# A change to a kernel

A Trainium2 kernel in Tile. Each change is traced through the code before it is run; then its result is given, and at the end why.

## The inputs

From the reference program:

~~~python
D_MODEL = 1024
BATCH = 1
SEQ = 1024
DEPTH = 2
CTX_LEN = 256
GRID_W = 64
MLA_HEADS = 4
QK_NOPE = 64
QK_ROPE = 32
V_DIM = 64
Q_LORA = 256
KV_LORA = 128
ATTN_W = MLA_HEADS * V_DIM
Q_BLOCK = 128
ROPE_BASE = 10000.0
AXIS_DIM = QK_ROPE // 2
AXIS_FREQS = AXIS_DIM // 2
CONV_W = 256
CONV_K = 31
FOURIER_W = 256
FOURIER_GROUPS = 4
FOURIER_GDIM = FOURIER_W // FOURIER_GROUPS
SGU_W = 256
SGU_GROUPS = 4
SGU_GDIM = SGU_W // SGU_GROUPS
CHUNK = 128
MIX_W = ATTN_W + CONV_W + FOURIER_W + SGU_W
Q_OFF = 0
KV_OFF = Q_OFF + Q_LORA
ROPE_OFF = KV_OFF + KV_LORA
CONV_OFF = ROPE_OFF + QK_ROPE
FOUR_OFF = CONV_OFF + 2 * CONV_W
SGU_OFF = FOUR_OFF + FOURIER_W
GATE_OFF = SGU_OFF + 2 * SGU_W
IN_DIM = GATE_OFF + MIX_W
RMS_EPS = 1e-6
LN_EPS = 1e-5
DEPTH_2 = 1
MEM_LEN = 256
A_HEADS = 4
A_QK_DIM = 64
A_V_DIM = 2 * A_QK_DIM
B_HEADS = 4
B_HEAD_DIM = 64
DILATED_PATTERNS = ((128, 1), (512, 4), (2048, 16))
DILATED_BLK = 128
C_HEADS = 4
C_HEAD_DIM = 64
IDX_HEADS = 8
IDX_DIM = 64
def setup_inputs(seed=0):
    out = dict(first_inputs(seed))
    for name, value in second_inputs(seed + 1).items():
        if name != "x":
            out[name + "_2"] = value
    return out
def setup_inputs(seed=0):
    import zlib
    import numpy as np
    out = dict(_drawn_inputs(seed))
    spreads = {}
    factors = {'ctx': 8.0,
     'c_ctx': 3.421,
     'b_ada': 4.029,
     'norm_g': 5.925,
     'q_norm_g': 8.0,
     'w_uq': 3.15,
     'kv_norm_g': 8.0,
     'conv_b': 8.0,
     'conv_ln_g': 8.0,
     'conv_ln_b': 8.0,
     'b_pw': 8.0,
     'b_fourier': 8.0,
     'sgu_ln_g': 8.0,
     'sgu_ln_b': 8.0,
     'b_s': 2.747,
     'lam_q1_2': 6.112,
     'lam_k1_2': 5.173,
     'norm_mem_2': 5.234,
     'norm_memkv_2': 3.687,
     'conv_b_2': 11.74,
     'lam_q2_2': 4.678,
     'lam_k2_2': 3.669}
    for name, (base, spread) in spreads.items():
        noise = np.random.default_rng([zlib.crc32(name.encode()), seed]).standard_normal(out[name].shape)
        drawn = base * np.exp(spread * noise) if base else spread * noise
        out[name] = __import__('jax').numpy.asarray(drawn.astype(out[name].dtype))
    for name, factor in factors.items():
        out[name] = (out[name] * factor).astype(out[name].dtype)
    return out
~~~

## The kernel

This version passes the check below. Parts that the changes do not touch are left out, as marked.

~~~python
import math
from contextlib import ExitStack
import numpy as np
import concourse.bass as bass
import concourse.tile as tile
from concourse import mybir
F32 = mybir.dt.float32
F32R = mybir.dt.float32r
I32 = mybir.dt.int32
BF16 = mybir.dt.bfloat16
AF = mybir.ActivationFunctionType
ALU = mybir.AluOpType
# ... lines 13 to 27 left out
class Body:
    def __init__(self, ctx, tc, I, out, dbg=None):
        self.tc, self.nc, self.I, self.out, self.dbg = tc, tc.nc, I, out, dbg
        e = ctx.enter_context
        self.const = e(tc.tile_pool(name="const", bufs=1))
        self.pg = e(tc.tile_pool(name="pg", bufs=NPAGES))
# ... lines 34 to 40 stand in the diff
    def mm(self, out, a, b, start=True, stop=True):
        self.log.append(self.nc.tensor.matmul(out, a, b, start=start, stop=stop).ins)
    def tr(self, out, src, ident=None):
        self.log.append(self.nc.tensor.transpose(out, src, self.ident if ident is None else ident).ins)
    def load(self, dst, src, ahead=120):
# ... lines 46 to 54 left out
    def page(self, name, dt=F32):
        return self.pg.tile([128, 2048 if dt == BF16 else 1024], dt, name=name, tag="pg")
    def ring(self, name, tag, dt=F32):
        return self.pg.tile([128, 1024], dt, name=name, tag=tag, bufs=RAW if tag == "wr" else PARTS)
    def half(self, name, dt=F32, tag="half", bufs=4, n=512):
        return self.sm.tile([128, n], dt, name=name, tag=tag, bufs=bufs)
    def small(self, name, n=8):
        return self.sm.tile([128, n], F32, name=name, tag=f"s{n}", bufs=3 if n > 32 else 8)
    def bank(self, name, tag="b"):
        return self.ps.tile([128, 512], F32, name=name, tag=tag, bufs=2 if tag == "b" else 1)
    def bank2(self, name):
        return self.ps.tile([128, 1024], F32, name=name, tag="b2", bufs=2)
# ... lines 67 to 73 left out
    def tick(self, n=1):
        for _ in range(n):
            for b in self.back:
                if b:
                    i = b.pop(0)()
                    if i is not None:
                        self.after(i, 1)
    def flush(self):
# ... lines 82 to 87 stand in the diff
        (eng or self.lo_engine()).tensor_tensor(lo, src, hi.bitcast(F32), op=ALU.subtract)
    def plan(self, srcs, parts=True):
        for s in srcs:
            self.queue.append([s, parts, None, None, None])
    def _load(self):
# ... lines 93 to 99 left out
    def _part(self):
# ... lines 101 to 108 left out
        self.split(q[2], q[3], q[4])
    def take(self):
        i = self.taken
        self.taken += 1
        n = len(self.queue)
        while self.parted <= min(i + PARTS - 1, n - 1):
            if self.loaded <= self.parted:
                self._load()
            self._part()
        while self.loaded < min(i + PARTS - 1 + RAW, n):
            self._load()
        q = self.queue[i]
        return (q[3], q[4]) if q[1] else q[2]
    def mm3(self, out, pairs, first=True, last=True):
        mm = self.mm
        n = len(pairs)
        for i, ((ah, al), (bh, bl)) in enumerate(pairs):
            mm(out, al, bh, start=(first and i == 0), stop=False)
            mm(out, ah, bl, start=False, stop=False)
            mm(out, ah, bh, start=False, stop=(last and i == n - 1))
    def rsqrt(self, v, n):
        V = self.nc.vector
        yi = self.sm.tile([128, 24], I32, name="yi", tag="yi", bufs=8)[:, :n]
        t = self.small("nt", 24)[:, :n]
        V.tensor_scalar(yi, v.bitcast(I32), 1, None, op0=ALU.logical_shift_right)
        V.tensor_scalar(yi, yi, -1.0, float(0x5F3759DF), op0=ALU.mult, op1=ALU.add)
        y = yi.bitcast(F32)
        for _ in range(3):
# ... lines 137 to 140 left out
    def ln_stats(self, views):
        V = self.nc.vector
        n = len(views)
        mv = self.small("mv", 8)
        for i, v in enumerate(views):
# ... lines 146 to 149 left out
        ve = self.small("ve")
        V.tensor_scalar(ve[:, :n], m2[:, :n, 1], LN_EPS, None, op0=ALU.add)
        return [mv[:, 2 * i:2 * i + 1] for i in range(n)], self.rsqrt(ve[:, :n], n)
    def setup(self):
        nc, I, c = self.nc, self.I, self.const
        self.ident = c.tile([128, 128], F32, name="ident")
        nc.sync.dma_start(self.ident, I["k_ident"])
        self.ones = c.tile([128, 1], F32, name="ones")
        nc.gpsimd.memset(self.ones, 1.0)
# ... lines 159 to 164 left out
        for i in range(NV // 128):
            r = self.small("vrow", 128)
# ... lines 167 to 169 left out
    def clear(self, x):
        self.nc.gpsimd.tensor_copy(x, self.zero[0:x.shape[0]].to_broadcast(list(x.shape)))
    def new_sum(self):
        return [None]
    def add_square(self, s, x, scale=1.0, eng=None):
        w = x.shape[1]
        sq = self.page("sq")[:, :w]
        self.nc.scalar.activation(sq, x, AF.Square, scale=scale)
        if s[0] is None:
            s[0] = sq
        else:
            (eng or self.nc.vector).tensor_tensor(s[0], s[0], sq, op=ALU.add)
    def add_square_halves(self, s, x, scale=1.0):
        if s[0] is None:
            s[0] = self.page("ssum")
            self.nc.scalar.activation(s[0], x, AF.Square, scale=scale)
            return
        for c in (slice(0, 512), slice(512, 1024)):
            sq = self.half("sqh")
            self.nc.scalar.activation(sq, x[:, c], AF.Square, scale=scale)
            self.nc.vector.tensor_tensor(s[0][:, c], s[0][:, c], sq, op=ALU.add)
# ... lines 191 to 196 left out
    def token_sums(self, s, p, c0):
        n = s.shape[1] // 128
        for i in range(n):
            self.mm(p[:, c0 + i:c0 + i + 1], s[:, i * 128:(i + 1) * 128], self.ones)
    def rstd(self, sums, dims, eps=RMS_EPS):
        p = self.bank("pss")
        v = self.small("ms", 24)
        c = 0
        for s, d in zip(sums, dims):
            n = s.shape[1] // 128
            self.token_sums(s, p, c)
# ... lines 208 to 211 left out
    def spread(self, r, b):
        for i in range(r.shape[1]):
            self.tr(b[:, i * 128:(i + 1) * 128], r[:, i:i + 1].to_broadcast([128, 128]))
        return b
    def rows(self, r, name):
        t = self.page(name)
        self.nc.scalar.copy(t, self.spread(r, self.bank2("pR")))
        return t
    def h_new(self, ctx=False):
        if not ctx:
            return [(self.page("hh", F32R), self.page("hl", F32R)) for _ in range(8)]
        p = [(self.page("hch", F32R), self.page("hcl", F32R)) for _ in range(2)]
        return [tuple(x[:, (k % 4) * 256:(k % 4) * 256 + 256] for x in p[k // 4]) for k in range(8)]
    def normed(self, x, R, dst, scale, shift=None, eng=None):
        V, S = self.nc.vector, self.nc.scalar
# ... lines 227 to 229 left out
        if shift is None:
            V.scalar_tensor_tensor(t, x, scale, R, op0=ALU.mult, op1=ALU.mult)
        else:
            V.tensor_tensor(t, x, R, op=ALU.mult)
            self.turn = not self.turn
            if self.turn:
# ... lines 236 to 238 left out
        self.split(t, *dst, eng)
    def gemm_cm(self, *args, **kw):
        for r in self.gemm_steps(*args, **kw):
            pass
        return r
    def gemm_steps(self, W, h, name, ctx=None, tick=1, order=None):
        m = W[0].shape[2]
        ks = list(order or range(W[0].shape[1]))
        x = c = None
        outs = []
        if h is not None:
            x = self.bank2(name)[:m]
            outs += [(x[:, s], lambda k, s=s: (h[k][0][:, s], h[k][1][:, s]))
                     for s in (slice(0, 512), slice(512, 1024))]
        if ctx is not None:
            c = self.bank(name + "c", "c")[:m, :256]
            outs.append((c, lambda k: ctx[k]))
        for k in ks:
            hi, lo = W[0][:, k, :], W[1][:, k, :]
            for o, v in outs:
                self.mm(o, lo, v(k)[0], start=(k == ks[0]), stop=False)
            for o, v in outs:
                self.mm(o, hi, v(k)[1], start=False, stop=False)
            for o, v in outs:
                self.mm(o, hi, v(k)[0], start=False, stop=(k == ks[-1]))
            if k == ks[-1]:
                self.tick(tick)
            yield x, c
    def gemm_tm(self, out, Ws, h, i, first=True, last=True):
        pairs = []
        for hi, lo in Ws:
            for kk in range(hi.shape[1]):
                a = tuple(v[:, i * 128:(i + 1) * 128] for v in h[len(pairs)])
                pairs.append((a, (hi[:, kk, :], lo[:, kk, :])))
        self.mm3(out, pairs, first, last)
    @staticmethod
    def chunks(w, cols=None):
        v = w.rearrange("(k p) c -> p k c", p=128)
        cols = range(0, w.shape[1], 128) if cols is None else cols
        return [v[:, :, c:c + 128] for c in cols]
    def ada_setup(self):
        nc = self.nc
        r = self.small("crow", 128)[:16]
        nc.sync.dma_start(r, self.I["cc"])
        s = self.small("csil", 128)[:16]
# ... lines 284 to 286 left out
        t = self.small("cst", 16)
# ... lines 288 to 292 left out
        self.split(c, self.cst[:, :, 0:2], self.cst[:, :, 2:4], nc.vector)
# ... lines 294 to 298 left out
    def ada_half(self, l, g, d):
        nc = self.nc
        V = nc.vector
        acc = self.bank("padr")[:4]
        n = 0
        for j in range(4):
            for x in self.take():
                for k in range(2):
                    self.mm(acc, self.cst[:, 2 * j + k, :], x[:, k, :], start=(n == 0), stop=(n == 15))
                    n += 1
        rows = self.half("adarow")[:4]
        nc.scalar.copy(rows, acc)
# ... lines 311 to 314 left out
    def ada_columns(self, l, g, b, j, n):
        V = self.nc.vector
        o = self.ada[l][:, g, :, j:j + n]
        bias = self.col(l * 128 + V_ADA + g * 8 + j, n)[:, None, :].to_broadcast([128, 2, n])
        for r in range(b.shape[1]):
            V.tensor_tensor(o, b[:, r], o if r else bias, op=ALU.add)
        if g == 1:
            V.scalar_tensor_tensor(
                o, o, 1.0, self.col(l * 128 + V_NORM + j, n)[:, None, :].to_broadcast([128, 2, n]),
                op0=ALU.add, op1=ALU.mult)
    def ada_loads(self, g):
        w = self.I["w_ada"][0].rearrange("(k p) c -> p k c", p=128)
        tiles = []
        for k in range(8):
            t = self.page("wada")
            self.load(t, w[:, k, g * 1024:(g + 1) * 1024], 1)
            tiles.append(t)
        return tiles
    def ada_first(self, g, tiles, parts):
        n = 4 if parts else 2
        acc = [self.bank("padf", t)[:n] for t in "cd"]
        for k, t in enumerate(tiles):
            a, W = self.cst32[:, k, :], [t]
            if parts:
                a, W = self.cst[:, k, :], [self.ring("wah", "wh", F32R), self.ring("wal", "wl", F32R)]
                self.split(t, *W, self.nc.vector)
            for i, w in enumerate(W):
                for d in range(2):
                    self.mm(acc[d], a, w[:, d * 512:(d + 1) * 512], start=(k == 0 and i == 0),
                            stop=(k == 7 and i == len(W) - 1))
        rows = self.page("adarow")[:n]
        for d in range(2):
            self.nc.scalar.copy(rows[:, d * 512:(d + 1) * 512], acc[d])
# ... lines 348 to 357 left out
        I = self.I
# ... lines 359 to 383 left out
    def finish(self, i, y, yc):
        hi, lo = self.page("fyh", F32R), self.page("fyl", F32R)
        self.split(y, hi, lo)
# ... lines 387 to 404 left out
        nc, I = self.nc, self.I
# ... lines 406 to 411 left out
    def channel_transform(self, dch, wf):
# ... lines 413 to 415 left out
        A = []
# ... lines 417 to 425 left out
    def layer1(self, l, h, hc, ctx_out, A):
        nc, I = self.nc, self.I
        V, S, G = nc.vector, nc.scalar, nc.gpsimd
# ... lines 429 to 713 left out
    def mla_start(self, l, h, hc, ctx_out):
        I = self.I
        V, S, G = self.nc.vector, self.nc.scalar, self.nc.gpsimd
# ... lines 717 to 766 left out
    def mla(self, l, st, yg, ctx_out):
        nc, I = self.nc, self.I
        V, S, G = nc.vector, nc.scalar, nc.gpsimd
# ... lines 770 to 842 left out
        V.tensor_tensor(rc, pr, rc, op=ALU.mult)
        pw = qproj(3)
        V.tensor_tensor(rsn, pw, rsn, op=ALU.mult)
        G.tensor_tensor(rc, rc, rsn, op=ALU.add)
# ... lines 847 to 851 left out
        for hd in range(4):
# ... lines 853 to 863 left out
        def unit(hd, qv, both, yd):
# ... lines 865 to 874 left out
            for i in range(2):
                if both:
# ... lines 877 to 884 left out
                    S.activation(x, p, AF.Exp, scale=scale, bias=st[:, 4 + i:5 + i],
                                 accum_out=st[:, 6 + i:7 + i])
# ... lines 887 to 890 left out
                S.activation(c, c, AF.Exp, scale=scale, bias=st[:, 4 + i:5 + i],
                             accum_out=st[:, 8 + i:9 + i])
# ... lines 893 to 933 left out
        for hd in range(4):
# ... lines 935 to 945 left out
    def residual(self, y, yc, xsrc, gate, sums, each, order=range(8)):
        V = self.nc.vector
        xs = []
        for m in range(8):
            W = self.take()
# ... lines 951 to 971 left out
    def residual_parts(self, y, xsrc, gate, prior, each, scale, order=range(8)):
        V = self.nc.vector
        h = []
        for m in range(8):
            W = self.take()
# ... lines 977 to 979 left out
            p, _ = self.gemm_cm(W, y, "pres", order=order)
            if gate is None:
# ... lines 982 to 984 left out
            h.append(self.scaled(x, scale(m)))
            each(m, x)
        return h
    def norm_h(self, xs, r, scale, shift=None, between=lambda: None):
        R = self.rows(r[:, :8], "R")
        ctx = r.shape[1] > 8
        S = self.nc.scalar
        h, hc = self.h_new(), None
        if ctx:
            Rc = self.sm.tile([128, 256], F32, name="Rc", tag="avt", bufs=4)
            S.copy(Rc, self.spread(r[:, 8:10], self.bank("pRc", "c"))[:, :256])
# ... lines 996 to 1002 left out
    def to_cm(self, tiles, each):
        w = len(tiles) * 128
        for k in range(8):
            b = (self.bank2 if w > 512 else self.bank)("ptr")[:, :w]
            for i, x in enumerate(tiles):
                self.tr(b[:, i * 128:(i + 1) * 128], x[:, k * 128:(k + 1) * 128])
            each(k, b)
    def tile_sums(self, tiles, ss, j):
        for i, x in enumerate(tiles):
            self.nc.vector.tensor_tensor_reduce(j, x, x, scale=1.0, scalar=0.0, op0=ALU.mult,
                                                op1=ALU.add, accum_out=ss[:, i:i + 1])
    def first(self):
        nc, I = self.nc, self.I
        V, S = nc.vector, nc.scalar
# ... lines 1017 to 1024 left out
        A = self.channel_load(0)
        x0 = [self.dr.tile([1024, 1024], F32, name="x0"), self.dr.tile([256, 1024], F32, name="xc0")]
        ss = self.small("ss", 16)
        tiles = []
        for i in range(10):
# ... lines 1030 to 1032 left out
            tiles.append(t)
        xT = [self.page("xT") for _ in range(8)]
        xcT = [self.page("xcT") for _ in range(2)]
        sq = self.page("sq")
        wa = [self.ada_loads(0)]
        self.tile_sums(tiles, ss, sq)
        V.tensor_scalar(ss[:, :10], ss[:, :10], 1.0 / D, RMS_EPS, op0=ALU.mult, op1=ALU.add)
        r = self.rsqrt(ss[:, :10], 10)
        def put(k, b):
            S.copy(xT[k], b)
        def putc(k, b):
            S.copy(xcT[k // 4][:, (k % 4) * 256:(k % 4) * 256 + 256], b)
        self.to_cm(tiles[:8], put)
        wa.append(self.ada_loads(1))
        self.to_cm(tiles[8:], putc)
# ... lines 1048 to 1056 left out
        A = self.channel_transform(*A)
        self.second_setup()
        y, yc = self.layer1(0, h, hc, True, A)
        A = self.channel_load(1)
# ... lines 1061 to 1080 left out
        A = self.channel_transform(*A)
        y, _ = self.layer1(1, h, hc, False, A)
# ... lines 1083 to 1089 left out
        V.tensor_tensor(gg, self.col(W_FG, 8), self.col(W_MIX, 8), op=ALU.mult)
# ... lines 1091 to 1093 left out
        r2 = self.small("r2", 16)
        for i in range(2):
            self.token_sums(s[i][0], p, 8 * i)
        V.tensor_scalar(r2[:, 0:8], p[:, 0:8], 1.0 / D, RMS_EPS, op0=ALU.mult, op1=ALU.add)
        r = self.rsqrt(r2[:, 0:8], 8)
        m2 = self.small("m2", 16)
# ... lines 1100 to 1106 left out
    def second_setup(self):
# ... lines 1108 to 1111 left out
        for i in range(3):
            w = 384
            oh = self.half("oh")[:32, :w]
            nc.scalar.dma_start(oh, self.I["k_oh"][:, i * w:(i + 1) * w])
            ad = self.half("ad")[:12, :w]
            nc.scalar.dma_start(ad, self.I["k_badd"][:, i * w:(i + 1) * w])
            p = self.bank("pgd")[:12, :w]
            self.mm(p, rb, oh)
# ... lines 1120 to 1130 left out
    def scores(self, qs, kk, L, name, mask=None):
        n, w = self.cut(L)
        p = self.bank2(name)
        for c in range(n):
            o = p[:, c * 512:c * 512 + w]
            self.mm(o, qs, kk[1][:, c * w:(c + 1) * w], start=True, stop=False)
            self.mm(o, qs, kk[0][:, c * w:(c + 1) * w], start=False, stop=mask is None)
            if mask is not None:
                self.mm(o, self.far, mask[:, c * w:(c + 1) * w], start=False, stop=True)
        return p.rearrange("p (c w) -> p c w", w=512)[:, :n, :w]
    def lam(self):
        nc = self.nc
        V, S = nc.vector, nc.scalar
        t = self.half("lam")
        nc.scalar.dma_start(t[:, :256], self.rows_bcast(self.I["lam"], 0, 256))
        r = self.small("lamr")
        for i in range(2):
            V.tensor_tensor_reduce(t[:, 256:320], t[:, i * 128:i * 128 + 64],
                                   t[:, i * 128 + 64:i * 128 + 128], scale=1.0, scalar=0.0,
                                   op0=ALU.mult, op1=ALU.add, accum_out=r[:, i:i + 1])
# ... lines 1151 to 1154 left out
    def second_plan(self):
        I = self.I
# ... lines 1157 to 1160 left out
        self.plan(self.chunks(w, [c for c0, _, n, _ in self.QK for c in range(c0, c0 + n, 128)]))
# ... lines 1162 to 1167 left out
    def second(self, h, x2, r2):
        nc, I = self.nc, self.I
        V, S, G = nc.vector, nc.scalar, nc.gpsimd
        p, _ = self.gemm_cm(self.take(), h, "pik")
# ... lines 1172 to 1175 left out
        for e in range(2):
            r = slice(64 * e, 64 * e + 64)
            S.copy(ik[0][r], t[0:64])
# ... lines 1179 to 1181 left out
        S.copy(iwr[0:8], p[64:72])
# ... lines 1183 to 1188 left out
        rr = self.small("rr")
        V.tensor_tensor(rr, r2[:, 8:16], r2[:, 8:16], op=ALU.mult)
        V.tensor_tensor(iw, iw, rr[:, :, None].to_broadcast([128, 8, 8]), op=ALU.mult)
        iq = []
        for j in range(4):
            p, _ = self.gemm_cm(self.take(), h, "piq")
            for e in range(2):
                q = self.page("iq", F32R)
                r, o = slice(64 * e, 64 * e + 64), slice(64 - 64 * e, 128 - 64 * e)
                S.copy(q[r], p[r])
                V.tensor_tensor(q[o], p[r], q[r].bitcast(F32), op=ALU.subtract)
                iq.append(q)
        tri = self.small("tri", 128)
        nc.sync.dma_start(tri, I["k_tri"])
        place = {2: (0, 0), 4: (0, 384), 3: (1, 0), 5: (2, 0), 6: (3, 0), 7: (4, 0)}
        scp = [self.page("scr") for _ in range(5)]
        wide = [self.page("sel", BF16) for _ in range(4)]
        mplace = {7: (0, 0), 6: (0, 1024), 5: (1, 0), 4: (1, 768), 3: (1, 1408), 2: (2, 0)}
        cmask = {i: wide[a][:, o:o + 128 * (i + 1)] for i, (a, o) in mplace.items()}
        upto = wide[2][:, 384:1408]
        V.scalar_tensor_tensor(upto[:, :128], tri, 0.0, self.ident, op0=ALU.is_lt, op1=ALU.add)
        G.tensor_copy(upto[:, 128:], self.ones.to_broadcast([128, 896]))
        junk = [wide[3][:, e * 1024:(e + 1) * 1024] for e in range(2)]
        def select(i, act):
# ... lines 1213 to 1216 left out
            st = self.small("sel", 8)
# ... lines 1218 to 1220 left out
            def count(c, sub=False):
                if act and not sub:
                    return S.activation(J, x, AF.Sign, bias=c, accum_out=cnt)
                return V.tensor_scalar(junk[0][:, :L], x, c, 0.0, op0=ALU.is_ge, op1=ALU.add,
                                       accum_out=cnt)
            yield count(self.zero)
# ... lines 1227 to 1233 left out
            for k in range(30, -1, -1):
                yield count(st[:, 6:7])
# ... lines 1236 to 1242 left out
            if act:
                V.tensor_scalar(m, c, -1.0, None, op0=ALU.mult)
                V.scalar_tensor_tensor(v, m, 1.5 * 2.0 ** -24, m, op0=ALU.mult, op1=ALU.add)
                yield count(v, True)
# ... lines 1247 to 1254 left out
            yield V.tensor_scalar(junk[0][:, :L], x, v, 0.0, op0=ALU.is_gt, op1=ALU.add,
                                  accum_out=cnt)
            V.tensor_scalar(r, cnt, -1.0, 256.0, op0=ALU.mult, op1=ALU.add)
            for _ in range(REST):
                yield None
            et = self.half("et", BF16, n=1024)
            for a in range(0, i + 1, 4):
                n = min(4, i + 1 - a)
                b = self.bank("pet")
                for k in range(n):
                    self.tr(b[:, k * 128:(k + 1) * 128], eq[:, (a + k) * 128:(a + k + 1) * 128])
                S.copy(et[:, a * 128:(a + n) * 128], b[:, :n * 128])
# ... lines 1267 to 1273 stand in the diff
                            upto[:, o - 128 * k:e - 128 * k], start=(k == 0), stop=(k == e // 128 - 1))
                V.scalar_tensor_tensor(eq[:, a:e], p[:, :e - a], r, eq[:, a:e], op0=ALU.is_gt,
                                       op1=ALU.mult)
            yield V.scalar_tensor_tensor(cmask[i], x, v, eq, op0=ALU.is_lt, op1=ALU.add)
        qk = self.dr.tile([4096, 1024], F32, name="qk")
        qk2 = qk.rearrange("(e r) c -> r e c", e=2)
        vd = self.dr.tile([1024, 1024], F32, name="vd")
        jobs = [(r0 + j * 128, sc) for _, r0, n, sc in self.QK for j in range(n // 128)]
        def project(tick):
            r0, sc = jobs.pop(0)
            for p, _ in self.gemm_steps(self.take(), h, "pqk2", tick=tick):
                yield
            t, hi = self.page("qkt"), self.page("qkh", F32R)
            S.activation(t, p, AF.Copy, scale=sc)
            G.tensor_tensor(t, t, R2, op=ALU.mult)
            S.copy(hi, t)
            lo = t.bitcast(F32R)
            G.tensor_tensor(lo, t, hi.bitcast(F32), op=ALU.subtract)
            nc.sync.dma_start(qk2[r0:r0 + 128, 0, :], hi.bitcast(F32))
            nc.sync.dma_start(qk2[r0:r0 + 128, 1, :], t)
            yield
        for i in (7, 6, 5, 4, 3, 2):
# ... lines 1296 to 1301 left out
            for hd in range(8):
                next(job)
# ... lines 1304 to 1310 left out
            V.tensor_tensor(sc[:, L - 128:], sc[:, L - 128:], tri, op=ALU.add)
            act = i in ACT
            g = select(i, act)
            self.back[act].extend([lambda g=g: next(g)] * ((36 if act else 35) + REST))
            next(job)
# ... lines 1316 to 1322 stand in the diff
        def stack_q(row):
            q = self.page("qs", F32R)
            for e in range(2):
                self.load(q[64 * e:64 * e + 64].bitcast(F32), qk2[row:row + 64, e, :])
            return q
# ... lines 1328 to 1335 left out
        def ready_qk(hd):
# ... lines 1337 to 1343 left out
            if hd < 4:
                maps.append((stack_q(rows[1][0]), stack_k(rows[1][1], self.page)))
            return maps, strip
        def ready_v(hd):
            c0, n = (hd * 128, 128) if hd < 4 else (512 + (hd - 4) * 64, 64)
            raw = (self.page if n == 128 else self.half)("vraw")
            raw = raw.rearrange("p (t c) -> p t c", c=n)
            self.load(raw, vd.rearrange("(t p) c -> p t c", p=128)[:, :, c0:c0 + n])
            if n == 128:
                return lambda: raw
            return lambda: beside(raw, hd)
        def beside(raw, hd):
            v = self.page("v2", F32R).rearrange("p (t e c) -> p t e c", t=8, e=2)
            e = hd % 2
# ... lines 1358 to 1363 stand in the diff
                p = self.bank("pv2", "cd"[i // 2 % 2])
                for e in range(2):
                    self.gemm_tm(p[:, e * 256:(e + 1) * 256], W, h, i + e)
                self.tick(TK // 2)
                t = self.half("vt2")
                for e in range(2):
                    c = slice(e * 256, (e + 1) * 256)
                    S.activation(t[:, c], p[:, c], AF.Copy, scale=r2[:, 8 + i + e:9 + i + e])
# ... lines 1372 to 1379 stand in the diff
            n, w = self.cut(L)
            bias = strip[:, L - 1::-1] if L < 1024 else strip[:, ::-1]
            b3 = bias.rearrange("p (c w) -> p c w", w=w)
            st = self.small("cst")
            P = []
            for m, (q, kk) in enumerate(maps):
                p = self.scores(q[:, i * 128:(i + 1) * 128], kk, L, "psc",
                                mask[i] if mask is not None and i >= 2 else None)
                t = self.page("P")[:, :L]
                V.tensor_tensor_reduce(t.rearrange("p (c w) -> p c w", w=w), p, b3, scale=1.0,
                                       scalar=3e38, op0=ALU.add, op1=ALU.min,
                                       accum_out=st[:, m:m + 1])
                S.activation(t, t, AF.Exp, scale=-1.0, bias=st[:, m:m + 1],
                             accum_out=st[:, 2 + m:3 + m])
                P.append(t)
            return P, st
        both = []
        def pav(i):
            if not both:
                both.append(self.bank("pav", "d"))
            return both[0][:, i % 2 * 256:i % 2 * 256 + 256]
        def unit_a(data, i, o, hs):
            P, st = weights(data, i, None)
            V.tensor_copy(hs[:, i:i + 1], st[:, 2:3])
# ... lines 1404 to 1406 left out
            yield
            pt = self.page("pth")
            for a in range(0, i + 1, 4):
                n = min(4, i + 1 - a)
                pb = self.bank("ppt")
                for k in range(n):
                    self.tr(pb[:, k * 128:(k + 1) * 128], P[0][:, (a + k) * 128:(a + k + 1) * 128])
                S.copy(pt[:, a * 128:(a + n) * 128], pb[:, :n * 128])
            po = pav(i)
# ... lines 1416 to 1427 stand in the diff
            Ps = []
            for i in (2 * b, 2 * b + 1):
                P, st = weights(data, i, mask)
                V.tensor_copy(hs[:, 2 * i + e:2 * i + e + 1], st[:, 2:3])
                Ps.append(P[0])
            yield
            pt = []
            for a in range(0, nk, 4):
# ... lines 1436 to 1438 left out
                for d in range(2):
                    pb = self.bank("ppt")
                    for k in range(kn):
                        none = a + k > 2 * b + d
                        self.tr(pb[:, k * 128:(k + 1) * 128], self.zero.to_broadcast([128, 128]) if none else
                                Ps[d][:, (a + k) * 128:(a + k + 1) * 128])
                    self.split(pb.rearrange("p (k c) -> p k c", c=128)[:, :kn, :],
                               *(x[:, :kn, d * 128:(d + 1) * 128] for x in p3), V)
                pt += [tuple(x[:, k, :] for x in p3) for k in range(kn)]
            po = pav(b)
            for k, (ph, pl) in enumerate(pt):
                v = data[2][:, k]
                self.mm(po, v, pl, start=(k == 0), stop=False)
                self.mm(po, v, ph, start=False, stop=(k == nk - 1))
            r, z = slice(64 * e, 64 * e + 64), slice(64 - 64 * e, 128 - 64 * e)
            t = self.sm.tile([128, 256], F32, name="avt", tag="avt", bufs=4)
            S.copy(t[r], po[z])
            V.tensor_tensor(o[r, b * 256:(b + 1) * 256], po[r], t[r], op=ALU.add)
            yield
        y = []
        yd = [self.dr.tile([1024, 1024], F32, name=f"yd{i}") for i in range(2)]
        def to_y(o):
            t = (self.page("yh", F32R), self.page("yl", F32R))
            self.split(o, *t, G)
            j = len(y)
            y.append(t)
            if j < 7:
# ... lines 1466 to 1488 stand in the diff
                    c = (4 * g + i) * 128
# ... lines 1490 to 1496 stand in the diff
            work += [(hd, i, i == order[0], i == order[-1]) for i in order]
        acc, open_, ends = {}, [], []
        def second_half():
# ... lines 1500 to 1506 stand in the diff
                if hd + 1 < 12:
                    data[hd + 1] = ready_qk(hd + 1) + (ready_v(hd + 1),)
                if hd < 4 or hd % 2 == 0:
                    acc[hd] = (self.page("oA"), self.small("hs", 16))
                else:
                    acc[hd] = acc[hd - 1]
            o, hs = acc[hd]
            if hd < 4:
                u = unit_a(data[hd], i, o, hs)
            else:
                u = unit_bc(data[hd], cmask if hd >= 8 else None, i, o, hd % 2, hs)
            self.tick(TA)
# ... lines 1519 to 1521 left out
            if step >= KV0 and (step - KV0) % KV == 0:
                next(kv, None)
            next(u)
            open_.append((hd, u, last))
            if len(open_) > (LA_A if hd < 4 else LA_BC):
# ... lines 1527 to 1547 stand in the diff
        up, dn = self.chunks(I["w_up"]), I["w_down"].rearrange("(f p) c -> p f c", p=128)
        for f in range(22):
            self.plan([up[f], up[22 + f]] + ([dn[:, f - 1:f, :]] if f else []))
        self.plan([dn[:, 21:22, :]])
        x3 = self.dr.tile([1024, 1024], F32, name="x3")
# ... lines 1553 to 1564 left out
        y = self.memory(h, mem, r)
# ... lines 1566 to 1569 left out
    def memory_kv(self):
        nc, I = self.nc, self.I
        V, S = nc.vector, nc.scalar
        kd = [self.dr.tile([1024, 256], F32, name=f"mk{i}") for i in range(2)]
        vd = [self.dr.tile([256, 1024], F32, name=f"mv{i}") for i in range(2)]
        yield kd, vd
        tiles = []
        for i in range(2):
            t = self.page("mem")
# ... lines 1579 to 1585 stand in the diff
            V.tensor_scalar(t, t, r[:, i:i + 1], None, op0=ALU.mult)
        mT = self.h_new(True)
        def put(k, b):
            hi, lo = mT[k]
            S.activation(hi, b, AF.Copy, scale=self.col(W_MKV + k))
            V.scalar_tensor_tensor(lo, b, self.col(W_MKV + k), hi.bitcast(F32), op0=ALU.mult,
# ... lines 1592 to 1601 stand in the diff
                nc.sync.dma_start(kd[i][m * 128:(m + 1) * 128, :],
# ... lines 1603 to 1619 stand in the diff
        kd, vd = mem
        kT, vm = [], []
        for i in range(2):
            kT.append([self.page("mk", F32R) for _ in range(2)])
            vm.append([self.page("mv", F32R) for _ in range(2)])
            for j in range(2):
                self.load(kT[i][j].bitcast(F32).rearrange("p (k c) -> p k c", c=256),
                          kd[i].rearrange("(k p) c -> p k c", p=128)[:, 4 * j:4 * j + 4, :])
                self.load(vm[i][j].bitcast(F32), vd[i][j * 128:(j + 1) * 128, :])
        y = [None] * 8
        rs = self.small("rs", 16)
        for i, f in enumerate((0.0625, -0.0625)):
            V.tensor_scalar(rs[:, 8 * i:8 * i + 8], r, f, None, op0=ALU.mult)
        def project(hd):
            q = []
            for m in range(2):
                p, _ = self.gemm_cm(self.take(), h, "pmq")
                t = (self.page("mqh", F32R), self.page("mql", F32R))
                self.split(p, *t, V)
                q.append(t)
            return q
        def weights(hd, q, g):
            p = self.bank2("pms")
            p3 = p.rearrange("p (t c) -> p t c", c=256)
            for i in range(4):
                t0 = g * 512 + i * 128
                self.mm3(p3[:, i, :], [
# ... lines 1647 to 1649 left out
            st = self.small("mst", 16)
# ... lines 1651 to 1653 left out
            for i in range(4):
                S.activation(P[:, i * 256:(i + 1) * 256], p3[:, i, :], AF.Exp,
                             scale=rs[:, 4 * g + i:4 * g + i + 1], bias=st[:, 4 + i:5 + i], accum_out=st[:, 8 + i:9 + i])
# ... lines 1657 to 1661 left out
        def values(hd, P, g):
            ph = self.page("pth", F32R)
            pl = self.page("ptl", F32R)
            for k in range(2):
# ... lines 1666 to 1668 left out
                s = slice(k * 512, (k + 1) * 512)
                self.split(b, ph[:, s], pl[:, s], V)
            for m in range(2):
                b = self.bank("pmo", "cd"[m])
                c0 = hd * 256 + m * 128
                self.mm3(b, [(tuple(x[k][:, c0:c0 + 128] for x in vm),
                              (ph[:, k * 512:(k + 1) * 512], pl[:, k * 512:(k + 1) * 512]))
                             for k in range(2)])
                s = slice(g * 512, (g + 1) * 512)
                self.split(b, *(x[:, s] for x in y[2 * hd + m]), V)
        q = project(0)
        for hd in range(4):
# ... lines 1681 to 1688 left out
    def ffn(self, h, x4, r):
        nc, I = self.nc, self.I
        V, S, G = nc.vector, nc.scalar, nc.gpsimd
        R = self.rows(r, "R4")
        x = []
        def up(f):
            t = []
            for v in range(2):
                j = f + v * 22
                p, _ = self.gemm_cm(self.take(), h, "pup")
# ... lines 1699 to 1705 left out
                t.append(c)
                yield
            S.activation(t[0], t[0], AF.Silu)
            G.tensor_tensor(t[0], t[0], t[1], op=ALU.mult)
            g = (self.page("gh", F32R), self.page("gl", F32R))
            self.split(t[0], *g, V)
            yield g
        def down(g):
            w = self.take()
            for m in range(8):
                for d in range(2):
                    p = self.bank("pdn", "bcbd"[(2 * m + d) % 4])
                    s = slice(d * 512, (d + 1) * 512)
                    self.mm3(p, [(tuple(t[:, 0, m * 128:(m + 1) * 128] for t in w),
# ... lines 1720 to 1722 left out
        for f in range(22):
            u = up(f)
            next(u)
            if f == 0:
                for m in range(8):
                    x.append(self.page("x"))
                    self.load(x[m], x4[m * 128:(m + 1) * 128, :])
            next(u)
            if prev is not None:
                down(prev)
            prev = next(u)
# ... lines 1734 to 1736 left out
        for i in range(8):
# ... lines 1738 to 1740 left out
            xt.append(self.page("xt"))
            S.copy(xt[i], b)
        w = self.take()
        ss = self.small("fss", 16)
        for i in range(8):
            b = self.bank2("pfin")
            for d in range(2):
                s = slice(d * 512, (d + 1) * 512)
                self.mm3(b[:, s], [(tuple(t[:, i * 128:(i + 1) * 128] for t in prev),
                                    tuple(t[:, 0, s] for t in w))])
            V.tensor_tensor(xt[i], xt[i], b, op=ALU.add)
            sq = self.page("sq")
            S.activation(sq, xt[i], AF.Square, accum_out=ss[:, i:i + 1])
            if i % 2 == 0:
                continue
            v = ss[:, i - 1:i + 1]
# ... lines 1757 to 1762 left out
def build(ctx, tc, I, out, dbg=None, stop=None):
# ... lines 1764 to 1767 left out
    if t is not None and stop is None:
        b.second(*t)
def constants():
# ... lines 1771 to 1778 left out
    S = np.stack([-s, s], 2).reshape(1024, 32)
# ... lines 1780 to 1783 left out
    for i in range(2):
        o = slice(64 * i, 64 * i + 64)
# ... lines 1786 to 1801 left out
    mult = (n <= 128).astype(int) + ((n % 4 == 0) & (n <= 512)) + (n % 16 == 0)
# ... lines 1803 to 1806 left out
def layout(i):
# ... lines 1808 to 1853 left out
    o["mem"] = a["mem_2"][0]
# ... lines 1855 to 1865 left out
    I = {n: nc.dram_tensor(n + "_dram", v.shape, mybir.dt.from_np(v.dtype), kind="ExternalInput").ap()
         for n, v in arrays.items()}
# ... lines 1868 to 1872 left out
~~~

## The check

Each version is built for the chip and then run in the instruction-level simulator with its race detector on. The run must end, and the outputs must be finite and agree with the reference within bounds. A version can fail by a data race, a semaphore race, a deadlock, NaN or inf, wrong values, a read of memory that it has not written, or a refusal by the build. The simulator fills memory that was never written with NaN and refuses most reads of bytes that still belong to an earlier tile. Tile gives a tile its slot at its first write; tiles of one tag take their slots in the order in which the code first writes them, while other ready work may be reordered; a deadlock over slots is found when the kernel is built.

## Change 1, to the kernel above

~~~diff
--- before.py
+++ after.py
@@ -34,7 +34,7 @@
         self.sm = e(tc.tile_pool(name="sm", bufs=8))
         self.ps = e(tc.tile_pool(name="ps", bufs=4, space=PSUM))
         self.dr = e(tc.tile_pool(name="dr", bufs=1, space=DRAM))
-        self.flip, self.turn = 0, False
+        self.flip, self.turn, self.pool = 0, False, False
         self.log = []
         self.queue, self.taken, self.loaded, self.parted = [], 0, 0, 0
         self.back = [], []
@@ -82,6 +82,8 @@
         self.tick(max(len(b) for b in self.back))
     def lo_engine(self):
         self.flip += 1
+        if self.pool:
+            return self.nc.gpsimd
         return self.nc.gpsimd if self.flip % 2 else self.nc.vector
     def split(self, src, hi, lo, eng=None):
         self.nc.scalar.copy(hi, src)
@@ -1267,7 +1269,7 @@
             yield None
             for a in range(0, L, 512):
                 e = min(L, a + 512)
-                p = self.bank("prank", "cd"[a // 512])
+                p = self.bank("prank")
                 for k in range(e // 128):
                     o = max(a, 128 * k)
                     self.mm(p[:, o - a:e - a], et[:, k * 128:(k + 1) * 128],
@@ -1316,7 +1318,7 @@
         while jobs:
             for _ in project(TK):
                 pass
-        LA_A, LA_BC, END = 3, 2, 2
+        LA_A, LA_BC = 3, 2
         nlam = self.lam()
         sub = self.const.tile([128, 1], F32, name="sub")
         V.tensor_scalar(sub, self.col(W_SUB), 1.0 - (0.8 - 0.6), None, op0=ALU.mult)
@@ -1358,6 +1360,10 @@
             self.split(raw, v[:, :, e, :], v[:, :, 1 - e, :], G)
             return v
         data = {0: ready_qk(0)}
+        kv = self.memory_kv()
+        mem = next(kv)
+        next(kv)
+        next(kv)
         for v0 in range(0, 1024, 256):
             W = [self.take(), self.take()]
             for i in range(0, 8, 2):
@@ -1372,8 +1378,7 @@
                 nc.sync.dma_start(vd[i * 128:(i + 2) * 128, v0:v0 + 256].rearrange(
                     "(e p) c -> p e c", p=128), t.rearrange("p (e c) -> p e c", e=2))
         data[0] += (ready_v(0)(),)
-        kv = self.memory_kv()
-        mem = next(kv)
+        self.pool = True
         def weights(data, i, mask):
             maps, strip, _ = data
             L = 128 * (i + 1)
@@ -1416,12 +1421,7 @@
             for k in range(i + 1):
                 self.mm(po[:, :128], data[2][:, k, :], pt[:, k * 128:(k + 1) * 128], start=(k == 0),
                         stop=(k == i))
-            s = slice(i * 128, (i + 1) * 128)
-            S.copy(o[:, s], po[:, :128])
-            sq = self.small("sqa", 128)
-            S.activation(sq, o[:, s], AF.Square)
-            self.mm(po[:, 128:129], sq, self.ones)
-            V.tensor_copy(hs[:, 8 + i:9 + i], po[:, 128:129])
+            S.copy(o[:, i * 128:(i + 1) * 128], po[:, :128])
             yield
         def unit_bc(data, mask, b, o, e, hs):
             nk = 2 * b + 2
@@ -1466,23 +1466,33 @@
                 for d, x in zip(yd, t):
                     nc.sync.dma_start(d[j * 128:(j + 1) * 128, :], x.bitcast(F32))
         def end_a(o, hs):
+            sq = self.page("sqa")
+            S.activation(sq, o, AF.Square)
             t = self.small("ea", 24)
             V.reciprocal(t[:, 0:8], hs[:, 0:8])
             V.tensor_tensor(t[:, 8:16], t[:, 0:8], t[:, 0:8], op=ALU.mult)
-            V.tensor_tensor(t[:, 8:16], t[:, 8:16], hs[:, 8:16], op=ALU.mult)
+            yield
+            p = self.bank("psa")
+            self.token_sums(sq, p, 0)
+            V.tensor_tensor(t[:, 8:16], t[:, 8:16], p[:, 0:8], op=ALU.mult)
             V.tensor_scalar(t[:, 8:16], t[:, 8:16], 1.0 / 128, RMS_EPS, op0=ALU.mult, op1=ALU.add)
             r = self.rsqrt(t[:, 8:16], 8)
             V.tensor_tensor(t[:, 16:24], r, t[:, 0:8], op=ALU.mult)
+            yield
             for g in range(2):
                 R = self.spread(t[:, 16 + 4 * g:20 + 4 * g], self.bank("pRa"))
                 s = slice(g * 512, (g + 1) * 512)
                 V.scalar_tensor_tensor(o[:, s], o[:, s], sub, R, op0=ALU.mult, op1=ALU.mult)
+            yield
             to_y(o)
+            yield
         def end_bc(o, hs):
             t = self.small("eb", 16)
             V.reciprocal(t, hs)
             wide = self.page("wide")
-            S.copy(wide.rearrange("p (t c) -> p t c", c=64), t[:, :, None].to_broadcast([128, 16, 64]))
+            G.tensor_copy(wide.rearrange("p (t c) -> p t c", c=64), t[:, :, None].to_broadcast([128, 16, 64]))
+            yield
+            yield
             for g in range(2):
                 R = self.bank("pRb")
                 for i in range(4):
@@ -1490,7 +1500,9 @@
                     self.tr(R[:, i * 128:(i + 1) * 128], wide[:, c:c + 128])
                 s = slice(g * 512, (g + 1) * 512)
                 V.tensor_tensor(o[:, s], o[:, s], R, op=ALU.mult)
+            yield
             to_y(o)
+            yield
         work = []
         for hd in range(12):
             order = (7, 0, 6, 1, 5, 2, 4, 3) if hd < 4 else (3, 0, 2, 1)
@@ -1500,7 +1512,7 @@
             hd, u, last = open_.pop(0)
             next(u)
             if last and (hd < 4 or hd % 2):
-                ends.append([END, hd])
+                ends.append((end_a if hd < 4 else end_bc)(*acc[hd]))
         step = 0
         for hd, i, first, last in work:
             if first:
@@ -1527,21 +1539,19 @@
                 second_half()
             if last and hd < 11:
                 data[hd + 1] = data[hd + 1][:2] + (data[hd + 1][2](),)
-            for x in ends:
-                x[0] -= 1
-            while ends and ends[0][0] <= 0:
-                hd = ends.pop(0)[1]
-                (end_a if hd < 4 else end_bc)(*acc[hd])
+            ends = [x for x in ends if next(x, 0) is None]
         for _ in kv:
             pass
         while open_:
             second_half()
-        for _, hd in ends:
-            end_bc(*acc[hd])
+        for x in ends:
+            for _ in x:
+                pass
         for j in range(7):
             y[j] = (self.page("yh", F32R), self.page("yl", F32R))
             for d, x in zip(yd, y[j]):
                 self.load(x.bitcast(F32), d[j * 128:(j + 1) * 128, :])
+        self.pool = False
         self.plan(self.chunks(I["w_out_2"]))
         self.plan(self.chunks(I["w_mq"]))
         self.plan(self.chunks(I["w_mo"]))
@@ -1579,7 +1589,10 @@
             self.load(t, I["mem"][i * 128:(i + 1) * 128, :])
             tiles.append(t)
         ss = self.small("mss")
-        self.tile_sums(tiles, ss, self.page("sq"))
+        sq = self.page("sq")
+        for i in range(2):
+            S.activation(sq, tiles[i], AF.Square, accum_out=ss[:, i:i + 1])
+        yield
         V.tensor_scalar(ss[:, :2], ss[:, :2], 1.0 / D, RMS_EPS, op0=ALU.mult, op1=ALU.add)
         r = self.rsqrt(ss[:, :2], 2)
         for i, t in enumerate(tiles):
@@ -1592,10 +1605,14 @@
                                    op1=ALU.subtract)
         yield
         self.to_cm(tiles, put)
+        both = self.bank("pm", "c")
         for m in range(8):
-            for k, (_, p) in enumerate(self.gemm_steps(self.take(), None, "pmk", mT, tick=0)):
-                if k % 4 == 0:
-                    yield
+            W = self.take()
+            p = both[:, m % 2 * 256:m % 2 * 256 + 256]
+            for a in range(2):
+                yield
+                self.mm3(p, [(tuple(w[:, k, :] for w in W), mT[k]) for k in range(4 * a, 4 * a + 4)],
+                         a == 0, a == 1)
             t = self.half("mkt", F32R)
             self.split(p, t[:, :256], t[:, 256:], V)
             for i in range(2):
@@ -1603,17 +1620,17 @@
                                   t[:, i * 256:(i + 1) * 256].bitcast(F32))
         for v0 in range(0, 1024, 256):
             W = [self.take(), self.take()]
-            p = self.bank("pmv", "c")
+            p = both
             for i in range(2):
                 for a in range(2):
                     yield
                     self.gemm_tm(p[:, i * 256:(i + 1) * 256], W[a:a + 1], mT[4 * a:4 * a + 4], i,
                                  a == 0, a == 1)
-            t = [self.half("mvt", F32R) for _ in range(2)]
-            self.split(p, *t, V)
-            for d, x in zip(vd, t):
-                nc.sync.dma_start(d[:, v0:v0 + 256].rearrange("(e p) c -> p e c", p=128),
-                                  x.bitcast(F32).rearrange("p (e c) -> p e c", e=2))
+                t = self.half("mvt", F32R)
+                self.split(p[:, i * 256:(i + 1) * 256], t[:, :256], t[:, 256:], V)
+                for j, d in enumerate(vd):
+                    nc.sync.dma_start(d[i * 128:(i + 1) * 128, v0:v0 + 256],
+                                      t[:, j * 256:(j + 1) * 256].bitcast(F32))
     def memory(self, h, mem, r):
         nc, I = self.nc, self.I
         V, S = nc.vector, nc.scalar
~~~

### Trace

1. The diff, hunk by hunk.
- `__init__` adds `self.pool`. `lo_engine` returns gpsimd while it is set.
- `prank` moves from tags "c"/"d" to "b" (two one-bank slots).
- `END` is dropped.
- `memory_kv` is created before the `pv2` loop and advanced three times. `self.pool = True` follows `ready_v(0)`.
- `unit_a` loses `sqa`, the column-128 matmul and the write of `hs[:, 8+i]`.
- `end_a` and `end_bc` become generators. `end_a` uses a page `sqa` and a bank `psa`; the copy into `wide` goes to gpsimd.
- `ends` holds generators and is rebuilt by a comprehension. The drain changes, and `pool` is reset.
- `memory_kv`: sums by ACT with `accum_out`, one more yield, one "c" bank `both` for K and V, `mm3` for `gemm_steps`, and one `mvt` half per token block.

2. Does any split without an engine have a PSUM source while `pool` is set? GpSimd has no PSUM access, as the Trainium skill's PSUM page states. Printed splits in that window: `unit_bc` passes V, both in `memory_kv` pass V, `to_y` and `beside` pass G with SBUF sources. `_part` passes none, but its source `q[2]` is a loaded SBUF ring tile. `self.pool = False` comes before `self.plan(self.chunks(I["w_out_2"]))`. Every gpsimd subtraction seen is SBUF to SBUF.

3. Where does the generator stand after three `next` calls? First: `yield kd, vd`. Second: the `mem` loads, two Square activations, the new yield. Third: `rsqrt`, scaling, `mT`, the yield before `to_cm`. No `take()` has run, so the `pv2` loop still takes its own weights. `both` gets no slot until the work loop, after the last `pv2` tile on "c" has its reader. `ss` (s8) lives only between two adjacent calls, with no tick between.

4. `accum_out=ss[:, i:i+1]` writes columns 0 and 1, and `ss[:, :2]` is all that is read. The two activations share the scratch `sq`, whose contents nobody reads.

5. Who else uses "c" while `both` lives? `gemm_steps` takes it only with `ctx`, and the K loop no longer calls that. `pav` is "d"; the `prank` jobs that ticks may run in this time are now "b". Slots total 2 (b) + 4 (b2) + 1 + 1 = 8 banks. `pmo` and other "c" users come after `for _ in kv: pass`.

6. Can "b" starve? Ticks occur at `gemm_steps` (holding b2), in the `pv2` loop (holding c or d) and in the work loop. `psa`, `pRa`, `pRb`, `pet` and `ppt` are each read before the next yield. No default bank is held across a tick in the printed lines.

7. K accumulation in `both`. m=0: columns 0:256; a=0 gives k 0..3 with start on the first matmul, a=1 gives k 4..7 with stop on the last. m=1: columns 256:512, and its start clears the whole bank's bits. By then m=0's group is complete, and clearing touches bits, not data. m=7 uses 256:512 again. Is group m=1 a collision with the split still reading m=0? Same bank, two engines: the dependency tracking serializes same-bank pairs within one tensor. Operands: `w[:, k, :]` is [128,128], `mT[k]` [128,256], output [128,256]. The products lo·hi, hi·lo, hi·hi match the removed ones.

8. V loop. For i=0: a=0 with `mT[0:4]`, a=1 with `mT[4:8]`, then the split of columns 0:256. For i=1: the start comes after group 0 has closed, then the split of 256:512. `t[:, :256]` is hi and goes to `vd[0]`; `t[:, 256:]` is lo to `vd[1]`, rows `i*128`. `memory` reads `vd[i][j*128:...]` with i as hi/lo and j as block, which agrees. Column `v0` runs 0 to 768, covering 1024.

9. A possible cycle: the second `take()` of a pair prepares a ring tile that may need the slot of `W[0]`, released only after the i=1 matmuls. Those now wait for ACT's read of group 0 in the same bank. Is that ACT read stuck behind the ring copy? A tile gets its slot at first write, and other ready work may pass one that has none. The `mvt` copy has another tag, so it can be scheduled first, then PE, then the release. No cycle within a tag follows.

10. `end_a` data. `hs[:, 0:8]` is written by each unit's `V.tensor_copy(hs[:, i:i+1], ...)`; `hs[:, 8:16]` is no longer read. `sq` is [128,1024], so `token_sums` makes eight one-column products into `p[:, 0:8]`, one complete group each, column i for block i as before. The V multiply has one PSUM input. All eight blocks of `o` exist: the generator is made in `second_half` after the last unit's `next(u)`, and `open_` is FIFO.

11. `end_bc`: `t` is [128,16] with every column 2i+e filled by both heads of the pair. The gpsimd broadcast copy reads and writes SBUF. `wide` is transposed at the third step.

12. Order of `y`. `to_y` runs on the fourth `next` in both generators: `end_a` has three yields before it, `end_bc` three. Ends created in order therefore append in order. The final drain is sequential. Eight results come out, indices 0 to 6 stored and 7 kept. `next(x, 0) is None` keeps a yielded None and drops an exhausted one. `second_half` only appends, and its closure sees the rebound `ends`.

13. Small tiles across yields: `ea` (s24, eight slots) crosses two yields, with one `nt` per `rsqrt` call in between. `eb` is consumed in its first step. Neither can fill its tag.

14. Pages: two `mem` pages now live through the `pv2` loop, and `o`, `sqa` or `wide` live across a few more iterations. `NPAGES` and several page users are in left-out lines, so the peak cannot be formed. After the `pv2` loop the 16 pages of `h` are free. This remains an open risk of a slot deadlock, without a printed line that shows one.

15. Weighing: no fault was reached. The riskiest new access is the shared bank `both`, with starts for one half while the other half is being evacuated. It is closed by sequential groups (`a == 0, a == 1`) and same-bank serialization. The residual doubt is page pressure. The forecast is that the version passes.

Verdict before the run: it passes the check (chance of passing: 80 in 100).

### Result

The version passed the check.

## Why change 1 passed

A near version deadlocked:

~~~text
DeadlockException: Deadlock detected!
Tile prank_16141 (needed by I-16142, InstMatmult from kernel.py::42) is waiting for a slot of tag 'c' of pool 'ps' (bufs=1); all of that tag's slots are held by pm_15211.
Tile wh_16717 (needed by I-16719, InstTensorCopy from kernel.py::89) is waiting for a slot of tag 'wh' (without tag= or offset=, a tile's tag is its name) of pool 'pg' (bufs=3); all of that tag's slots are held by wh_16477, wh_16483, wh_16713.
Tile wr_19144 (needed by I-19145, InstDMACopy from kernel.py::99) is waiting for a slot of tag 'wr' (without tag= or offset=, a tile's tag is its name) of pool 'pg' (bufs=3); all of that tag's slots are held by wr_16487, wr_19132, wr_19138.
[cut]
~~~

From that version to this one:

~~~diff
--- before.py
+++ after.py
@@ -1270,5 +1270,5 @@
             for a in range(0, L, 512):
                 e = min(L, a + 512)
-                p = self.bank("prank", "cd"[a // 512])
+                p = self.bank("prank")
                 for k in range(e // 128):
                     o = max(a, 128 * k)
~~~

The place most likely to break is the tag "c", which has one slot. `both = self.bank("pm", "c")` is now taken once in `memory_kv` and kept through all K and V steps. `next(kv, None)` spreads those steps over the work loop, where `self.tick(TA)` can still run selection jobs. The line that keeps it right is `p = self.bank("prank")`: tag "b" has two slots, and each `prank` tile is read by `V.scalar_tensor_tensor(eq[:, a:e], ...)` before the job yields.

The near version differs only in `self.bank("prank", "cd"[a // 512])`, which asks for "c" at a = 0. Its message names that tile, `prank_16141`, waiting for "c" held by `pm_15211`. `pm` is released only after its last K and V products, which need further weight tiles, and the message also shows `wh_16717` and `wr_19144` waiting for slots. What keeps those products waiting on the `prank` job is not named in the message shown, and parts of the loop are left out.

The rule, from the code and the message: a one-slot tile kept across generator steps must not share its tag with a job run between them if the tile's remaining steps wait in turn for that job. Tile found the cycle at build, so no program reaches a chip.

The trace in hindsight. The forecast was right. Step 5 decided it: it asked who else uses "c" while `both` lives and answered that the `prank` jobs "are now "b"". It did not say that the old tag would deadlock, which the near version's message now shows. Step 6 closed the other side for "b", though its list of tiles omits `prank`; the code reads that tile before any yield. Step 15 ranked the starts in one half of `both` as the riskiest access, while the near run points to the long hold of its slot. Step 14 rested on left-out lines, and step 9 on an assumption about scheduling; the pass settles the page-slot doubt and the ring-cycle doubt for this build.

To carry over. When a change keeps a tile of a one-slot PSUM tag alive across generator steps, list every job that can run between those steps, and where one takes the same tag before the tile's last reader, check that the tile's remaining steps do not wait for that job.
